# A change to a kernel

A Trainium2 kernel in raw Bass. Each change is traced through the code before it is run; then its result is given, and at the end why.

## The inputs

From the reference program:

~~~python
D_MODEL = 1024
BATCH = 1
SEQ = 1024
DEPTH = 1
DEC_BATCH = 8
DEC_SEQ = 8
PAST_LEN = 2048
PAGE_SIZE = 128
D_ATTN = D_MODEL // 2
D_CONV = D_MODEL - D_ATTN
HEAD_DIM = 64
N_HEADS = D_ATTN // HEAD_DIM
N_KV_HEADS = 2
KV_DIM = N_KV_HEADS * HEAD_DIM
WINDOW = 128
BLOCK = 128
CONV_WIDTH = 31
CONV_GROUPS = 8
MEM_LEN = 256
MEM_HEADS = 4
MEM_HEAD_DIM = D_MODEL // MEM_HEADS
N_GROUPS = 4
EXPERTS_PER_GROUP = 8
N_EXPERTS = N_GROUPS * EXPERTS_PER_GROUP
TOP_K = 2
D_EXPERT = D_MODEL // 4
D_IN = D_ATTN + 2 * KV_DIM + 2 * D_CONV
EPS = 1e-6
NEG_INF = -1e30
kernel_name = 'hymba_swa_conformer_hmoe_step'
~~~

The reference program's inputs, by name, type and shape:

~~~text
x_prompt: float32 [1, 1024, 1024]
x_sample: float32 [8, 8, 1024]
cache_swa_k: float32 [1, 8, 128, 2, 64]
cache_swa_v: float32 [1, 8, 128, 2, 64]
state_conv: float32 [1, 8, 30, 512]
cache_mem_k: float32 [1, 8, 256, 4, 256]
cache_mem_v: float32 [1, 8, 256, 4, 256]
mem_prompt: float32 [1, 256, 1024]
norm_mix_g: float32 [1, 1024]
w_in: float32 [1, 1024, 1792]
q_norm_g: float32 [1, 64]
k_norm_g: float32 [1, 64]
attn_sinks: float32 [1, 8]
conv_dw_w: float32 [1, 31, 512]
conv_dw_b: float32 [1, 512]
conv_ln_g: float32 [1, 512]
conv_ln_b: float32 [1, 512]
w_out: float32 [1, 1024, 1024]
norm_xa_g: float32 [1, 1024]
norm_mem_g: float32 [1, 1024]
w_mq: float32 [1, 1024, 1024]
w_mk: float32 [1, 1024, 1024]
w_mv: float32 [1, 1024, 1024]
mq_norm_g: float32 [1, 256]
mk_norm_g: float32 [1, 256]
w_mo: float32 [1, 1024, 1024]
norm_ffn_g: float32 [1, 1024]
w_router_group: float32 [1, 1024, 4]
b_router_group: float32 [1, 4]
w_router_expert: float32 [1, 1024, 32]
b_router_expert: float32 [1, 32]
w_exp_gate: float32 [1, 32, 1024, 256]
w_exp_up: float32 [1, 32, 1024, 256]
w_exp_down: float32 [1, 32, 256, 1024]
~~~

## The kernel

This version passes the check below. Parts that the changes do not touch are left out, as marked.

~~~python
import numpy as np
import concourse.bass as bass
from concourse import mybir
from contextlib import ExitStack
D = 1024
DC = D // 128
SEQ, DEC_B, DEC_T = 1024, 8, 8
NS = DEC_B * DEC_T
NTOK = SEQ + NS
HEADS, HD, KVH = 8, 64, 2
CONV, TAPS = 512, 31
CC = CONV // 128
PAST = TAPS - 1
DIN = 512 + 2 * 128 + 2 * CONV
MEM, MH, MHD = 256, 4, 256
NG, EPG = 4, 8
NE, FE = 32, 256
NT = 9
OVER = 16
NSLOT = NE + OVER
EPS = 1e-6
MASKED = 1e30
SCALE, MSCALE = HD ** -0.5, MHD ** -0.5
CONSTS = [("ident", 128), ("mean", 128), ("dist", 256), ("dist_s", 192), ("tri", 128), ("ones", 128),
          ("iota", 128), ("tri33", 33), ("tok", NT), ("thr", 8), ("o16", OVER)]
CAT = {}
# ... lines 27 to 30 left out
NCONST = _at
def shape_constants():
    c = np.zeros((128, NCONST), np.float32)
    p = np.arange(128)
    def put(name, v):
        c[:v.shape[0], CAT[name][0]:CAT[name][1]] = v
# ... lines 37 to 41 left out
    dc = 128 + (t % DEC_T)[:, None] - np.arange(128)[None, :]
# ... lines 43 to 47 left out
    put("iota", np.tile(p[None, :], (128, 1)))
# ... lines 49 to 54 left out
    put("thr", np.tile(128.0 * np.arange(1, 9)[None, :], (128, 1)))
    put("o16", np.tile(np.arange(OVER)[None, :], (128, 1)))
    return c
def rows_of(s):
    return NS if s == 0 else 128
def build(nc, i, o):
    f32 = mybir.dt.float32
    i32 = mybir.dt.int32
    ALU = mybir.AluOpType
    ACT = mybir.ActivationFunctionType
    X = mybir.AxisListType.X
    ctx = ExitStack()
    with ctx:
        def sb(name, cols, dt=f32, rows=128):
            return ctx.enter_context(nc.sbuf_tensor(name, [rows, cols], dt))
        def sem(name):
            return ctx.enter_context(nc.semaphore(name))
        W = sb("W", 38912)
        RIN, ROUT, RMQ, RMO = 0, 14336, 22528, 30720
        G = sb("G", 12800)
        cst = sb("cst", 256)
        ident, meanw = cst[:, 0:128], cst[:, 128:256]
# ... lines 77 to 82 left out
        LG = sb("LG", NT * 36)
        WR = sb("WR", DC * 36)
# ... lines 85 to 90 left out
        st = sb("st", 96)
        def view(base, off, *dims):
            n = int(np.prod(dims))
            v = base[:, off:off + n]
            if len(dims) == 2:
                return v.rearrange("p (a b) -> p a b", a=dims[0])
            if len(dims) == 3:
                return v.rearrange("p (a b c) -> p a b c", a=dims[0], b=dims[1])
            if len(dims) == 4:
                return v.rearrange("p (a b c d) -> p a b c d", a=dims[0], b=dims[1], c=dims[2])
            return v
# ... lines 102 to 107 left out
        MKT = view(G, 0, DC, MEM)
        MV = view(G, 2048, 2, D)
        XR = [view(G, 4096 + 1024 * r, D) for r in range(4)]
        Z = view(G, 8192, D)
        HT = view(G, 9216, DC, 128)
        QN = view(G, 10240, 512)
        QT = view(G, 10752, 4, 128)
        KT = [view(G, 11264 + 128 * r, 128) for r in range(3)]
        VV = [view(G, 11648 + 128 * r, 128) for r in range(3)]
        KN = view(G, 12032, 128)
        TMP = view(G, 12160, 512)
        LND = view(G, 12672, 128)
        S = view(W, RMO, HEADS, 256)
        PT = view(W, RMO + 2048, 2, HEADS, 128)
        PTS = view(W, RMO + 2048, 2, HEADS, NS)
        OT = view(W, RMO + 4096, 4, 128)
        CT = view(W, RMO + 4608, CC, 128)
        UT = [view(W, RMO + 5120 + 640 * r, CC, 160) for r in range(2)]
        UTS = view(W, RMO + 5120, CC, DEC_B, PAST + DEC_T)
        Y = [view(W, RMO + 6400, CC, NS if r == 0 else 128) if r == 0 else view(W, RMO + 6400 + 512 * (r % 2), CC, 128) for r in range(NT)]
        U = view(W, RMO + 7424, 512)
        DIST = view(W, RMO + 7936, 256)
        JUNK = view(W, RMO, D)
        MK_N = view(W, RMO + 1024, MH, MHD)
        GMK = view(W, RMO + 2048, MHD)
        STAGE = view(W, RMO + 2304, 128)
        DWS = view(W, RMO + 2432, CONV)
        SK = view(W, RMQ, DEC_B, 128)
        SV = view(W, RMQ + 1024, DEC_B, 128)
        SKT = view(W, RMQ + 2048, DEC_B, 128)
        QP = view(W, RMQ + 3072, DEC_B, 4, NS)
        SST = view(W, RMQ + 5120, 2, CONV)
        DIST_S = view(W, RMQ + 6144, 192)
        QN2 = view(G, 10240, MH, MHD)
        QT2 = view(G, 11264, DC, 128)
        S2 = view(W, ROUT, MH, MEM)
        PT2 = view(W, ROUT + 1024, 2, MH, 128)
        OT2 = view(W, ROUT + 2048, DC, 128)
# ... lines 146 to 148 left out
        MKB = [view(W, RIN + 2048 * r, 2, D) for r in range(2)]
        MVB = [view(W, RIN + 4096 + 2048 * r, 2, D) for r in range(2)]
        MKTB = view(W, RIN + 8192, DC, MEM)
        QP2 = view(W, RIN + 10240, DEC_B, DC, NS)
        SQ3 = view(W, ROUT + 6144, D)
        RC = G[:, 0:NCONST - CAT["tri"][0]]
        def rc(name):
            lo = CAT[name][0] - CAT["tri"][0]
            return RC[:, lo:lo + CAT[name][1] - CAT[name][0]]
        tri, ones, iota, tri33, tok, thr, o16 = (rc(n) for n in ("tri", "ones", "iota", "tri33", "tok", "thr", "o16"))
        _r = [512]
        def rt(*dims):
            v = view(G, _r[0], *dims)
            _r[0] += int(np.prod(dims))
            return v
# ... lines 164 to 168 left out
        RM, RA = RM3.rearrange("p t e -> p (t e)"), RA3.rearrange("p t e -> p (t e)")
        RTOT, R_CNT, R_GT, ROV, RBASE = rt(NE), rt(1), rt(8), rt(128), rt(33)
        R_RANK, R_EXP, R_BASE, R_FL, R_ROW = (rt(2 * NT) for _ in range(5))
        RG8, RE3, R_EID = rt(2 * NT, 8), rt(OVER, NE), rt(OVER)
        RR, RQ = view(G, 9216, 2 * NT, 128), view(G, 11520, 2 * NT, NSLOT)
        SLOT = [0, 6144, RMQ, RMO]
        WGU = [view(W, a, DC, 2 * FE) for a in SLOT]
        WD = [view(W, a + 4096, 2, D) for a in SLOT]
        ZG = [view(W, ROUT + 1024 * r, D) for r in range(2)]
        HG = [view(W, ROUT + 2048 + 1024 * r, DC, 128) for r in range(2)]
        YB = [view(W, ROUT + 4096 + 1024 * r, D) for r in range(2)]
        EB = [view(W, ROUT + 6144 + 256 * r, FE) for r in range(2)]
        AB = [view(W, ROUT + 6656 + 256 * r, FE) for r in range(2)]
        AT = [view(W, ROUT + 7168 + 256 * r, 2, 128) for r in range(2)]
        CX = [view(W, RIN + 1024 * r, D) for r in range(2)]
        CY = [view(W, RIN + 2048 + 1024 * r, D) for r in range(4)]
        CO = [view(W, RIN + 6144 + 1024 * r, D) for r in range(2)]
        B = [ctx.enter_context(nc.psum_tensor(f"bank{k}", [128, 512], f32)) for k in range(8)]
        x1_d = nc.dram_tensor("x1_scratch", [NTOK, D], f32).ap()
        x2_d = nc.dram_tensor("x2_scratch", [NTOK, D], f32).ap()
        z3_d = nc.dram_tensor("z3_scratch", [NTOK, D], f32).ap()
        y_d = nc.dram_tensor("y_scratch", [NSLOT * 128, D], f32).ap()
        xs_flat = i["x_sample"].rearrange("b t d -> (b t) d")
        xp_flat = i["x_prompt"].rearrange("b t d -> (b t) d")
        def tok_rows(t, s):
            return t[SEQ:NTOK, :] if s == 0 else t[(s - 1) * 128:s * 128, :]
        def x_rows(s):
            return xs_flat if s == 0 else xp_flat[(s - 1) * 128:s * 128, :]
        V_MIX, V_XA, V_MEM, V_FFN, V_DWB, V_LNG, V_LNB, V_GQ, V_MQ = 0, 8, 16, 24, 32, 36, 40, 44, 45
        NV = 47
        def ring(name, n):
            return [sem(f"{name}{r}") for r in range(n)]
        M = {n: sem(n) for n in """c_in small_in wmk_in wmv_in win_in wout_in wmq_in wmo_in dist_in wr_in skv_in rconst_in
# ... lines 202 to 209 left out
            mkb_used mvb_used
# ... lines 211 to 214 left out
        AFTER, ALIAS = {}, {}
# ... lines 216 to 271 left out
        mk_in, mv_in = ring("mkb_in", 2), ring("mvb_in", 2)
        wexp_in, zg_in, y_out = ring("wexp_in", 4), ring("zg_in", 2), ring("y_out", 2)
        cx_in, cy_in, co_out = ring("cx_in", 2), ring("cy_in", 4), ring("co_out", 2)
        def bc(ap, n, axis):
            if axis == 2:
                return ap[:, :, None].to_broadcast([ap.shape[0], ap.shape[1], n])
            return ap[:, None, :].to_broadcast([ap.shape[0], n, ap.shape[1]])
        def key_range(s):
            return (0, 192) if s == 0 else (128, 256) if s == 1 else (0, 256)
        def load_expert(eng, e, u, landed):
            if isinstance(e, int):
                g, up, dn = i["w_exp_gate"][0, e], i["w_exp_up"][0, e], i["w_exp_down"][0, e]
            else:
                g, up, dn = (i[n][0, bass.ds(e, 1)].rearrange("o a b -> (o a) b")
                             for n in ("w_exp_gate", "w_exp_up", "w_exp_down"))
            eng.dma_start(WGU[u][:, :, 0:FE], g.rearrange("(c p) n -> p c n", p=128)).then_inc(landed, 16)
            eng.dma_start(WGU[u][:, :, FE:2 * FE], up.rearrange("(c p) n -> p c n", p=128)).then_inc(landed, 16)
            eng.dma_start(WD[u], dn.rearrange("(c p) n -> p c n", p=128)).then_inc(landed, 16)
        def load_rows(eng, dst, src, landed):
            rows = src.rearrange("(c p) n -> p c n", p=128)
            for c in range(0, DC, 2):
                eng.dma_start(dst[:, c:c + 2, :], rows[:, c:c + 2, :]).then_inc(landed, 16)
        def store_out(sp, s):
            sp.wait_ge(M["co_ready"], s + 1)
            dst = o["y_s"].rearrange("b t d -> (b t) d") if s == 0 else o["y_p"][0, (s - 1) * 128:s * 128, :]
            sp.dma_start(dst, CO[s % 2][0:rows_of(s), :]).then_inc(co_out[s % 2], 16)
        block = ctx.enter_context(nc.Block())
        @block.sync
        def _(sp):
# ... lines 301 to 345 left out
            for it in range(NT + 2):
# ... lines 347 to 383 left out
                if s3 == 6 or s3 == 7:
                    s = s3 - 6
                    sp.wait_ge(x1_out[s], 32)
                    sp.dma_start(XR[s][0:rows_of(s), :], tok_rows(x1_d, s)).then_inc(x1_in[s], 16)
            sp.wait_ge(M["wo_done"], 2 * NT)
            sp.wait_ge(M["x_sq"], NT + 3)
            load_rows(sp, w_mo, i["w_mo"][0], M["wmo_in"])
            for b in range(2, DEC_B):
                sp.wait_ge(M["mkb_used"], b - 1)
                sp.dma_start(MKB[b % 2], i["cache_mem_k"][0, b].rearrange("(h p) e d -> p h (e d)", p=128)).then_inc(mk_in[b % 2], 16)
            for it in range(NT + 2):
                s1, s2, s3 = it, it - 1, it - 2
# ... lines 396 to 406 left out
                if s2 == 0:
                    for b in range(2, DEC_B):
                        sp.wait_ge(M["mvb_used"], b - 1)
                        sp.dma_start(MVB[b % 2], i["cache_mem_v"][0, b].rearrange("(h p) e d -> p h (e d)", p=128)).then_inc(mv_in[b % 2], 16)
# ... lines 411 to 413 left out
                if s2 == 2:
                    sp.wait_ge(M["mvb_used"], DEC_B)
                    for e in range(2):
                        load_expert(sp, e, e, wexp_in[e])
# ... lines 418 to 425 left out
            def store_y(n, u):
                sp.wait_ge(M["yb_readyA"], n + 1)
                sp.wait_ge(M["yb_readyD"], n + 1)
                if isinstance(n, int):
                    dst = y_d[n * 128:(n + 1) * 128, :]
                else:
                    dst = y_d[bass.ds(n * 128, 128), :]
                sp.dma_start(dst, YB[u % 2]).then_inc(y_out[u % 2], 16)
# ... lines 434 to 462 left out
        def _(pool):
# ... lines 464 to 466 left out
            def rsqrt(src, dst, rs_sem, mul):
                pool.tensor_scalar(dst, src, mul, EPS, ALU.mult, ALU.add).then_inc(M["mean_eps"], 1)
                means[0] += 1
                pool.wait_ge(M["mean_eps"], means[0])
                half = mhalf[0:dst.shape[0], 0:1].to_broadcast([dst.shape[0], dst.shape[1]])
                pool.tensor_tensor(dst, dst, half, ALU.pow).then_inc(M[rs_sem], 1)
            def norm_x(n, rows):
                pool.wait_ge(M["x_sq"], n + 1)
                rsqrt(st[0:rows, n % 2:n % 2 + 1], st[0:rows, 2 + n % 2:3 + n % 2], "x_rs", 1.0 / D)
# ... lines 476 to 496 left out
            norm_x(NT + 2, rows_of(0))
            pool.memset(QP2, 0.0).then_inc(M["qp2_zero"], 1)
            for it in range(NT + 2):
                s1, s2, s3 = it, it - 1, it - 2
# ... lines 501 to 510 left out
            def gather(col, landed, buf):
                pool.indirect_dma_start(out=buf, out_offset=None, in_=z3_d,
                                        in_offset=bass.IndirectOffsetOnAxis(ap=col, axis=0)).then_inc(landed, 16)
# ... lines 514 to 551 left out
        def _(pe):
# ... lines 553 to 558 left out
            def turn_z(n, rows):
                pe.wait_ge(M["z_ready"], n + 1)
                if n >= 1:
                    pe.wait_ge(M["ht_ready"], 2 * n)
                for half in range(2):
                    for c in range(4):
                        k = 4 * half + c
                        mm = pe.transpose(B[1 - half][:, c * 128:c * 128 + rows], Z[0:rows, k * 128:(k + 1) * 128], ident[0:rows, 0:rows])
                    mm.then_inc(M["zt_done"], 1)
            def project(bank, lo, hi, w, rows, at=0):
                for c in range(DC):
                    mm = pe.matmul(bank[0:rows, at:at + hi - lo], HT[:, c, 0:rows], w[:, c, lo:hi], start=(c == 0), stop=(c == DC - 1))
                return mm
            def ln_variance(s3):
                n3 = rows_of(s3)
                pe.wait_ge(M["ln_sq"], s3 + 1)
                for c in range(CC):
                    mm = pe.matmul(B[7][0:n3, 128:129], TMP[:, c * n3:(c + 1) * n3], meanw[:, 0:1], start=(c == 0), stop=(c == CC - 1))
                mm.then_inc(M["ln2_done"], 1)
            def ln_spread(s3):
                n3 = rows_of(s3)
                pe.wait_ge(M["ln_diag"], s3 + 1)
                pe.matmul(B[7][:, 256:256 + n3], meanw[0:n3, :], LND[0:n3, 0:n3], start=True, stop=True).then_inc(M["ln3_done"], 1)
# ... lines 582 to 609 left out
            for it in range(NT + 2):
# ... lines 611 to 737 left out
                if 0 <= s2 < NT:
                    if s3 >= 0:
                        pe.wait_ge(M["lnr_ready"], s3 + 1)
                    for half, (got, done) in enumerate((("ptA_ready", "pvA_done"), ("ptD_ready", "pvD_done"))):
# ... lines 742 to 749 left out
                        else:
                            for k, kt in enumerate(kts):
                                mm = pe.matmul(B[6 + half][:, :], VV[(s2 - 1 + kt) % 3], pt[:, kt, heads, :], start=(k == 0), stop=(k == len(kts) - 1))
                        mm.then_inc(M[done], 1)
            pe.wait_ge(M["x1_ready"], 2 * NT)
            for it in range(NT + 2):
                s1, s2, s3 = it, it - 1, it - 2
                if s1 < NT:
                    n1 = rows_of(s1)
                    if s1 >= 2:
                        pe.wait_ge(M["pt2A_ready"], AFTER["pt2A_ready"] + s1 - 1)
                        pe.wait_ge(M["pt2D_ready"], AFTER["pt2D_ready"] + s1 - 1)
                    if s1 >= 3:
                        pe.wait_ge(M["h3_ready"], 2 * (s1 - 2))
                    turn_z(s1 + NT + 2, n1)
                if 0 <= s2 < NT:
# ... lines 766 to 778 left out
                    if s2 == 0:
                        pe.wait_ge(M["qp2_ready"], AFTER["qp2_ready"] + DEC_B)
                        for b in range(DEC_B):
                            pe.wait_ge(mk_in[b % 2], 16 * (b // 2 + 1))
                            for mt in range(2):
                                for half, (got, done) in enumerate((("mkbA_ready", "mkb_tA"), ("mkbD_ready", "mkb_tD"))):
                                    if 2 * b + mt:
                                        pe.wait_ge(M[got], AFTER[got] + 2 * b + mt)
                                    for c in range(4):
                                        k = 4 * half + c
                                        mm = pe.transpose(B[4 + half][:, c * 128:(c + 1) * 128], MKB[b % 2][:, mt, k * 128:(k + 1) * 128], ident)
                                    mm.then_inc(M[done], 1)
                            pe.wait_ge(M["mkbA_ready"], AFTER["mkbA_ready"] + 2 * b + 2)
                            pe.wait_ge(M["mkbD_ready"], AFTER["mkbD_ready"] + 2 * b + 2)
                            for c in range(DC):
                                h = c // 2
                                mm = pe.matmul(B[2 + h // 2][0:n2, 256 * (h % 2):256 * (h % 2) + 256], QP2[:, b, c, :], MKTB[:, c, :],
                                               start=(b == 0 and c % 4 == 0), stop=(b == DEC_B - 1 and c % 4 == 3), skip_group_check=True)
                            mm.then_inc(M["mkb_used"], 1)
                        mm = None
                    else:
# ... lines 800 to 804 left out
                if s1 < NT:
# ... lines 806 to 808 left out
                    if s1 == 1:
                        pe.wait_ge(M["mkbA_ready"], AFTER["mkbA_ready"] + 2 * DEC_B)
                        pe.wait_ge(M["mkbD_ready"], AFTER["mkbD_ready"] + 2 * DEC_B)
                    for half in range(2):
                        project(B[4 + half], 512 * half, 512 * half + 512, w_mq, n1).then_inc(M["mq_done"], 1)
                if 0 <= s2 < NT:
                    pe.wait_ge(M["p2_ready"], AFTER["p2_ready"] + s2 + 1)
                    if s1 >= 3:
                        pe.wait_ge(M["h3_ready"], 2 * (s1 - 2))
                    for mt in range(2):
                        for h in range(MH):
                            mm = pe.transpose(B[mt][:, h * 128:h * 128 + n2], S2[0:n2, h, mt * 128:(mt + 1) * 128], ident[0:n2, 0:n2])
                        mm.then_inc(M["pt2A_done" if mt == 0 else "pt2D_done"], 1)
                    pe.wait_ge(M["pt2A_ready"], AFTER["pt2A_ready"] + s2 + 1)
                    pe.wait_ge(M["pt2D_ready"], AFTER["pt2D_ready"] + s2 + 1)
                    if s2 == 0:
                        for b in range(DEC_B):
                            pe.wait_ge(mv_in[b % 2], 16 * (b // 2 + 1))
                            cols = slice(b * DEC_T, (b + 1) * DEC_T)
                            for c in range(DC):
                                for mt in range(2):
                                    mm = pe.matmul(B[6 + c // 4][:, (c % 4) * 128 + b * DEC_T:(c % 4) * 128 + (b + 1) * DEC_T],
                                                   MVB[b % 2][:, mt, c * 128:(c + 1) * 128], PT2[:, mt, c // 2, cols], start=(mt == 0), stop=(mt == 1))
                            mm.then_inc(M["mvb_used"], 1)
                    else:
                        for c in range(DC):
                            for mt in range(2):
                                mm = pe.matmul(B[6 + c // 4][:, (c % 4) * 128:(c % 4) * 128 + 128], MV[:, mt, c * 128:(c + 1) * 128], PT2[:, mt, c // 2, :], start=(mt == 0), stop=(mt == 1))
                            if c % 4 == 3:
                                mm.then_inc(M["pv2A_done" if c == 3 else "pv2D_done"], 1)
                if 0 <= s3:
                    n3 = rows_of(s3)
# ... lines 841 to 875 left out
            def turn_rows(n, u, rows_in, count, banks=(0, 1)):
                pe.wait_ge(rows_in, count)
                for half in range(2):
                    for c in range(4):
                        k = 4 * half + c
                        mm = pe.transpose(B[half][:, c * 128:(c + 1) * 128], ZG[u][:, k * 128:(k + 1) * 128], ident)
                    yield mm
            def gate_up(u, par):
                for c in range(DC):
                    mm = pe.matmul(B[2 + par][:, :], HG[par][:, c, :], WGU[u][:, c, :], start=(c == 0), stop=(c == DC - 1))
                return mm
            def down(u, par):
                for half in range(2):
                    for c in range(2):
                        mm = pe.matmul(B[6 + half][:, :], AT[par][:, c, :], WD[u][:, c, 512 * half:512 * half + 512], start=(c == 0), stop=(c == 1))
                    yield mm
# ... lines 892 to 948 left out
        def _(act):
# ... lines 950 to 952 left out
            def sum_sq(n, rows, src):
                act.activation(JUNK[0:rows, :], src[0:rows, :], ACT.Square, accum_out=st[0:rows, n % 2:n % 2 + 1]).then_inc(M["x_sq"], 1)
# ... lines 955 to 1059 left out
            for it in range(NT + 2):
                s1, s2, s3 = it, it - 1, it - 2
                if 0 <= s3:
                    n3 = rows_of(s3)
                    act.wait_ge(M["x2_ready"], AFTER["x2_ready"] + 2 * s3 + 2)
                    act.activation(SQ2[0:n3, :], XR[s3 % 4][0:n3, :], ACT.Square, accum_out=st[0:n3, 40:41]).then_inc(M["z3_sq"], 1)
                if s2 == 0:
                    for b in range(DEC_B):
                        for mt in range(2):
                            act.wait_ge(M["mkb_tA"], AFTER["mkb_tA"] + 2 * b + mt + 1)
                            if b:
                                act.wait_ge(M["mkb_used"], b)
                            act.activation(MKTB[:, 0:4, mt * 128:(mt + 1) * 128], B[4][:, :].rearrange("p (c t) -> p c t", c=4), ACT.Copy).then_inc(M["mkbA_ready"], 1)
                if 0 <= s2 < NT:
                    n2 = rows_of(s2)
                    act.wait_ge(M["nm2_ready"], AFTER["nm2_ready"] + s2 + 1)
                    if s2 >= 1:
                        act.wait_ge(M["pt2D_done"], AFTER["pt2D_done"] + s2)
                    for h in range(MH):
                        act.activation(S2[0:n2, h, :], B[2 + h // 2][0:n2, 256 * (h % 2):256 * (h % 2) + 256], ACT.Exp, bias=st[0:n2, 50 + h:51 + h], scale=MSCALE,
                                       accum_out=st[0:n2, 58 + h:59 + h]).then_inc(M["s2_exp"], 1)
                    act.wait_ge(M["pt2A_done"], AFTER["pt2A_done"] + s2 + 1)
                    if s2 >= 1:
                        act.wait_ge(M["pv2D_done"], AFTER["pv2D_done"] + s2 - 1) if s2 >= 2 else act.wait_ge(M["mvb_used"], DEC_B)
                    act.activation(PT2[:, 0, :, 0:n2], B[0][:, :].rearrange("p (h t) -> p h t", h=4)[:, :, 0:n2], ACT.Copy).then_inc(M["pt2A_ready"], 1)
                    if s2 == 0:
                        act.wait_ge(M["mvb_used"], DEC_B)
                    else:
                        act.wait_ge(M["pv2A_done"], AFTER["pv2A_done"] + s2)
                        act.wait_ge(M["mo_done"], AFTER["mo_done"] + 2 * s2)
                    act.activation(OT2[:, 0:4, 0:n2], B[6][:, :].rearrange("p (c t) -> p c t", c=4)[:, :, 0:n2], ACT.Copy).then_inc(M["ot2A_ready"], 1)
# ... lines 1091 to 1108 left out
            def expert_step(n, u, first):
                p = u % 2
                act.wait_ge(M["gu_done"], n + 1)
                act.activation(EB[p], B[2 + p][:, 0:FE], ACT.Exp, scale=-1.0).then_inc(M["gu_exp"], 1)
                act.wait_ge(M["at_done"], n + 1)
                act.activation(AT[p], B[4 + p][:, 0:256].rearrange("p (c t) -> p c t", c=2), ACT.Copy).then_inc(M["at_ready"], 1)
                if not first:
                    act.wait_ge(y_out[p], (n // 2) * 16 if isinstance(n, int) else (n - u) * 8 + (u // 2) * 16)
                act.wait_ge(M["dn_done"], n * 2 + 1)
                act.activation(YB[p][:, 0:512], B[6][:, :], ACT.Copy).then_inc(M["yb_readyA"], 1)
# ... lines 1119 to 1135 left out
        def _(dve):
            steps = [0]
            def link(ins):
                steps[0] += 1
                ins.then_inc(M["dve"], 1)
                dve.wait_ge(M["dve"], steps[0])
            def gain(v, n, rows=128):
                return cvec[:, v:v + n][:, :, None].to_broadcast([128, n, rows])
            def norm_z(n, rows, src):
                dve.wait_ge(M["x_rs"], n + 1)
                if n >= 1:
                    dve.wait_ge(M["zt_done"], 2 * n)
                dve.tensor_scalar(Z[0:rows, :], src[0:rows, :], st[0:rows, 2 + n % 2:3 + n % 2], None, ALU.mult).then_inc(M["z_ready"], 1)
            def take_hT(n, rows, v):
                for half in range(2):
                    dve.wait_ge(M["zt_done"], 2 * n + half + 1)
                    src = B[1 - half][:, :].rearrange("p (c t) -> p c t", c=4)[:, :, 0:rows]
                    dve.tensor_tensor(HT[:, 4 * half:4 * half + 4, 0:rows], src, gain(v + 4 * half, 4, rows), ALU.mult).then_inc(M["ht_ready"], 1)
# ... lines 1154 to 1201 left out
            CUTS = [28, 44, 52, 64, 72]
# ... lines 1203 to 1337 left out
                    dve.tensor_copy(OT[64:128, :, 0:n2], B[7][64:128, 0:4 * n2].rearrange("p (j t) -> p j t", j=4)).then_inc(M["otD_ready"], 1)
            norm_z(NT + 2, rows_of(0), XR[0])
            for it in range(NT + 2):
# ... lines 1341 to 1345 left out
                if 0 <= s2 < NT:
# ... lines 1347 to 1354 left out
                    if s2 == 0:
                        dve.wait_ge(M["qp2_zero"], AFTER["qp2_zero"] + 1)
                        dve.wait_ge(M["q2T_ready"], AFTER["q2T_ready"] + 2)
                        for b in range(DEC_B):
                            cols = slice(b * DEC_T, (b + 1) * DEC_T)
                            dve.tensor_copy(QP2[:, b, :, cols], QT2[:, :, cols]).then_inc(M["qp2_ready"], 1)
                        for b in range(DEC_B):
                            for mt in range(2):
                                dve.wait_ge(M["mkb_tD"], AFTER["mkb_tD"] + 2 * b + mt + 1)
                                if b:
                                    dve.wait_ge(M["mkb_used"], b)
                                dve.tensor_copy(MKTB[:, 4:8, mt * 128:(mt + 1) * 128], B[5][:, :].rearrange("p (c t) -> p c t", c=4)).then_inc(M["mkbD_ready"], 1)
# ... lines 1367 to 1373 left out
                if 0 <= s2 < NT:
                    if s2 == 0:
                        dve.wait_ge(M["mkb_used"], DEC_B)
                    for half in range(2):
                        if s2:
                            dve.wait_ge(M["sc2_done"], AFTER["sc2_done"] + 2 * (s2 - 1) + half + 1)
                        a = dve.tensor_reduce(st[0:n2, 42 + 2 * half:44 + 2 * half], B[2 + half][0:n2, :].rearrange("p (h m) -> p h m", h=2), X, ALU.max)
                        a.then_inc(M["dve"], 1)
                        steps[0] += 1
                    dve.wait_ge(M["dve"], steps[0])
                    dve.tensor_scalar(st[0:n2, 50:54], st[0:n2, 42:46], -MSCALE, None, ALU.mult).then_inc(M["nm2_ready"], 1)
                    dve.wait_ge(M["s2_exp"], AFTER["s2_exp"] + 4 * s2 + 4)
                    link(dve.reciprocal(st[0:n2, 82:86], st[0:n2, 58:62]))
                    dve.tensor_tensor(S2[0:n2, :, :], S2[0:n2, :, :], bc(st[0:n2, 82:86], MEM, 2), ALU.mult).then_inc(M["p2_ready"], 1)
                    dve.wait_ge(M["pt2D_done"], AFTER["pt2D_done"] + s2 + 1)
                    if s2 == 1:
                        dve.wait_ge(M["mvb_used"], DEC_B)
                    if s2 >= 2:
                        dve.wait_ge(M["pv2D_done"], AFTER["pv2D_done"] + s2 - 1)
                    dve.tensor_copy(PT2[:, 1, :, 0:n2], B[1][:, :].rearrange("p (h t) -> p h t", h=4)[:, :, 0:n2]).then_inc(M["pt2D_ready"], 1)
                    if s2 == 0:
                        dve.wait_ge(M["mvb_used"], DEC_B)
                    else:
                        dve.wait_ge(M["pv2D_done"], AFTER["pv2D_done"] + s2)
                        dve.wait_ge(M["mo_done"], AFTER["mo_done"] + 2 * s2)
                    dve.tensor_copy(OT2[:, 4:8, 0:n2], B[7][:, :].rearrange("p (c t) -> p c t", c=4)[:, :, 0:n2]).then_inc(M["ot2D_ready"], 1)
                if 0 <= s3:
                    for half in range(2):
# ... lines 1402 to 1404 left out
                        src = B[half][:, :].rearrange("p (c t) -> p c t", c=4)[:, :, 0:n3]
                        dve.tensor_tensor(H3[:, 4 * half:4 * half + 4, 0:n3], src, gain(V_FFN + 4 * half, 4, n3), ALU.mult).then_inc(M["h3_ready"], 1)
                    dve.wait_ge(M["rt_done"], s3 + 1)
                    if s3 == 0:
# ... lines 1409 to 1434 left out
            def first_max(oh, key, x, top, n):
                link(dve.tensor_reduce(top, x, X, ALU.max))
                link(dve.tensor_tensor(key, x, bc(top, n, 2), ALU.is_equal))
                link(dve.tensor_tensor(key, key, bc(down8[:, 8 - n:8], NT, 1), ALU.mult))
                link(dve.tensor_reduce(RT9, key, X, ALU.max))
                link(dve.tensor_tensor(oh, key, bc(RT9, n, 2), ALU.is_equal))
# ... lines 1441 to 1510 left out
            def take_rows(banks, buf, done, count, ready):
                for half in range(2):
                    dve.wait_ge(done, count + half)
                    dve.tensor_tensor(buf[:, 4 * half:4 * half + 4, :], B[half][:, :].rearrange("p (c t) -> p c t", c=4), gain(V_FFN + 4 * half, 4), ALU.mult).then_inc(ready, 1)
            def activate(p, e, a, sems, base):
                dve.tensor_scalar(e, e, 1.0, None, ALU.add).then_inc(sems, 1)
                dve.wait_ge(sems, base + 1)
                dve.reciprocal(e, e).then_inc(sems, 1)
                dve.wait_ge(sems, base + 2)
                dve.tensor_tensor(e, B[2 + p][:, 0:FE], e, ALU.mult).then_inc(sems, 1)
                dve.wait_ge(sems, base + 3)
                return dve.tensor_tensor(a, B[2 + p][:, FE:2 * FE], e, ALU.mult)
            def expert_step(n, u, first, more1, more2):
                p = u % 2
                dve.wait_ge(M["gu_exp"], n + 1)
                if not first:
                    dve.wait_ge(M["at_done"], n - 1)
                activate(p, EB[p], AB[p], M["ex_chain"], n * 3).then_inc(M["ab_ready"], 1)
                if more2:
                    take_rows(None, HG[p], M["zt4_done"], n * 2 + 5, M["hg_ready"])
                if not first:
                    dve.wait_ge(y_out[p], (n // 2) * 16 if isinstance(n, int) else (n - u) * 8 + (u // 2) * 16)
                dve.wait_ge(M["dn_done"], n * 2 + 2)
                dve.tensor_copy(YB[p][:, 512:1024], B[7][:, :]).then_inc(M["yb_readyD"], 1)
# ... lines 1535 to 1565 left out
_INS = ["x_prompt", "x_sample", "cache_swa_k", "cache_swa_v", "state_conv", "cache_mem_k", "cache_mem_v", "mem_prompt",
# ... lines 1567 to 1570 left out
_OUTS = [("y_p", (1, SEQ, D)), ("y_s", (DEC_B, DEC_T, D)), ("swa_k_p", (1, 1, 128, KVH, HD)), ("swa_v_p", (1, 1, 128, KVH, HD)),
         ("conv_p", (1, 1, PAST, CONV)), ("mem_k", (1, 1, MEM, MH, MHD)), ("mem_v", (1, 1, MEM, MH, MHD)),
         ("swa_k_s", (1, DEC_B, 128, KVH, HD)), ("swa_v_s", (1, DEC_B, 128, KVH, HD)), ("conv_s", (1, DEC_B, PAST, CONV))]
def kernel(**inputs):
# ... lines 1575 to 1579 left out
    for name in _INS:
        a = np.ascontiguousarray(inputs[name])
        arrays["in_" + name] = a
        i[name] = nc.dram_tensor("in_" + name, a.shape, f32, kind="ExternalInput").ap()
    arrays["in_consts"] = shape_constants()
    i["consts"] = nc.dram_tensor("in_consts", (128, NCONST), f32, kind="ExternalInput").ap()
    for name, shape in _OUTS:
        o[name] = nc.dram_tensor("out_" + name, shape, f32, kind="ExternalOutput").ap()
# ... lines 1588 to 1591 left out
~~~

## The check

Each version is built for the chip and then run in the instruction-level simulator with its race detector on. The run must end, and the outputs must be finite and agree with the reference within bounds. A version can fail by a data race, a semaphore race, a deadlock, NaN or inf, wrong values, a read of memory that it has not written, or a refusal by the build. The simulator fills memory that was never written with NaN and refuses most reads of bytes that still belong to an earlier tile.

## Change 1, to the kernel above

~~~diff
--- before.py
+++ after.py
@@ -147,9 +147,12 @@
         H3 = view(W, ROUT + 4096, DC, 128)
         SQ2 = view(W, ROUT + 5120, D)
         MKB = [view(W, RIN + 2048 * r, 2, D) for r in range(2)]
-        MVB = [view(W, RIN + 4096 + 2048 * r, 2, D) for r in range(2)]
-        MKTB = view(W, RIN + 8192, DC, MEM)
-        QP2 = view(W, RIN + 10240, DEC_B, DC, NS)
+        MVB = [view(W, RIN + 4096 + 2048 * r, 2, D) for r in range(2)] + MKB
+        MKTB = [view(W, RIN + 8192 + 2048 * r, DC, MEM) for r in range(2)]
+        QP2 = view(W, RIN + 12288, DEC_B, DC, 32)
+        S2S = view(W, ROUT, 2, MEM)
+        OS = view(W, ROUT + 512, 2, MHD)
+        PTP = view(W, ROUT + 3072, 4, 4, 128)
         SQ3 = view(W, ROUT + 6144, D)
         RC = G[:, 0:NCONST - CAT["tri"][0]]
         def rc(name):
@@ -207,7 +210,7 @@
             skt_done skt_ready qp_zero qp_ready sst_done sst_ready
             sc_done s_ready nm_ready s_exp p_ready ptA_done ptD_done ptA_ready ptD_ready pvA_done pvD_done otA_ready otD_ready
             conv_tap halo ln1_done xc_ready ln_sq ln_diag ln3_done ln2_done lnr_ready ln_rs v_act ln_exp ct_ready wo_done x1_ready
-            mkb_used mvb_used
+            mkb_used mvb_used ptp_zero os_ready oT_done
             z3_sq z3_rs z3_ready z3_out z3t_done h3_ready rt_done lg_ready
             r_arg r_exp ex_chain r_pref route_ready
             idx_copied gather_go zt4_done hg_ready gu_done gu_exp ab_ready at_done at_ready dn_done yb_readyA yb_readyD
@@ -269,7 +272,7 @@
                 first = ALIAS[first]
             M[name] = M[first]
         x_in, x1_in, x1_out, x2_out = ring("x_in", 4), ring("x1_in", 4), ring("x1_out", 4), ring("x2_out", 4)
-        mk_in, mv_in = ring("mkb_in", 2), ring("mvb_in", 2)
+        mk_in, mv_in = ring("mkb_in", 2), ring("mvb_in", 4)
         wexp_in, zg_in, y_out = ring("wexp_in", 4), ring("zg_in", 2), ring("y_out", 2)
         cx_in, cy_in, co_out = ring("cx_in", 2), ring("cy_in", 4), ring("co_out", 2)
         def bc(ap, n, axis):
@@ -287,6 +290,13 @@
             eng.dma_start(WGU[u][:, :, 0:FE], g.rearrange("(c p) n -> p c n", p=128)).then_inc(landed, 16)
             eng.dma_start(WGU[u][:, :, FE:2 * FE], up.rearrange("(c p) n -> p c n", p=128)).then_inc(landed, 16)
             eng.dma_start(WD[u], dn.rearrange("(c p) n -> p c n", p=128)).then_inc(landed, 16)
+        def spread_pt(mt, b):
+            dst = PTP[:, 2 * mt:2 * mt + 2, b, :].rearrange("p g (h q) -> p g h q", h=MH)[:, :, :, DEC_T * b:DEC_T * b + DEC_T]
+            src = B[mt][:, 0:256].rearrange("p (g h q) -> p g h q", g=2, h=MH)[:, :, :, DEC_T * b:DEC_T * b + DEC_T]
+            return dst, src
+        def gather_ot(g):
+            src = B[7][:, 256 * g:256 * g + 256].rearrange("p (e h q) -> p e h q", e=2, h=MH)
+            return OT2.rearrange("p (h e) t -> p e h t", e=2)[:, :, :, 32 * g:32 * g + 32], src
         def load_rows(eng, dst, src, landed):
             rows = src.rearrange("(c p) n -> p c n", p=128)
             for c in range(0, DC, 2):
@@ -389,7 +399,8 @@
             sp.wait_ge(M["x_sq"], NT + 3)
             load_rows(sp, w_mo, i["w_mo"][0], M["wmo_in"])
             for b in range(2, DEC_B):
-                sp.wait_ge(M["mkb_used"], b - 1)
+                sp.wait_ge(M["mkb_tA"], AFTER["mkb_tA"] + 2 * b - 2)
+                sp.wait_ge(M["mkb_tD"], AFTER["mkb_tD"] + 2 * b - 2)
                 sp.dma_start(MKB[b % 2], i["cache_mem_k"][0, b].rearrange("(h p) e d -> p h (e d)", p=128)).then_inc(mk_in[b % 2], 16)
             for it in range(NT + 2):
                 s1, s2, s3 = it, it - 1, it - 2
@@ -406,8 +417,12 @@
                     sp.dma_start(XR[k], tok_rows(x1_d, it + 2)).then_inc(x1_in[k], 16)
                 if s2 == 0:
                     for b in range(2, DEC_B):
-                        sp.wait_ge(M["mvb_used"], b - 1)
-                        sp.dma_start(MVB[b % 2], i["cache_mem_v"][0, b].rearrange("(h p) e d -> p h (e d)", p=128)).then_inc(mv_in[b % 2], 16)
+                        if b < 4:
+                            sp.wait_ge(M["mkb_tA"], AFTER["mkb_tA"] + 2 * b + 10)
+                            sp.wait_ge(M["mkb_tD"], AFTER["mkb_tD"] + 2 * b + 10)
+                        else:
+                            sp.wait_ge(M["mvb_used"], b - 3)
+                        sp.dma_start(MVB[b % 4], i["cache_mem_v"][0, b].rearrange("(h p) e d -> p h (e d)", p=128)).then_inc(mv_in[b % 4], 16)
                 if 0 <= s2 < NT:
                     sp.wait_ge(M["x2_ready"], AFTER["x2_ready"] + 2 * s2 + 2)
                     sp.dma_start(tok_rows(x2_d, s2), XR[s2 % 4][0:rows_of(s2), :]).then_inc(x2_out[s2 % 4], 16)
@@ -496,6 +511,8 @@
                     norm_x(s1 + 3, rows_of(s1 + 1))
             norm_x(NT + 2, rows_of(0))
             pool.memset(QP2, 0.0).then_inc(M["qp2_zero"], 1)
+            pool.wait_ge(M["wo_done"], 2 * NT)
+            pool.memset(PTP, 0.0).then_inc(M["ptp_zero"], 1)
             for it in range(NT + 2):
                 s1, s2, s3 = it, it - 1, it - 2
                 if s3 >= 0:
@@ -751,6 +768,17 @@
                             for k, kt in enumerate(kts):
                                 mm = pe.matmul(B[6 + half][:, :], VV[(s2 - 1 + kt) % 3], pt[:, kt, heads, :], start=(k == 0), stop=(k == len(kts) - 1))
                         mm.then_inc(M[done], 1)
+            def turn_memory(b):
+                pe.wait_ge(mk_in[b % 2], 16 * (b // 2 + 1))
+                for mt in range(2):
+                    for half, (got, done) in enumerate((("mkbA_ready", "mkb_tA"), ("mkbD_ready", "mkb_tD"))):
+                        if b:
+                            pe.wait_ge(M[got], AFTER[got] + 2 * b + mt - 1)
+                        bank = B[(4 if mt == 0 else 0) + half]
+                        for c in range(4):
+                            k = 4 * half + c
+                            mm = pe.transpose(bank[:, c * 128:(c + 1) * 128], MKB[b % 2][:, mt, k * 128:(k + 1) * 128], ident)
+                        mm.then_inc(M[done], 1)
             pe.wait_ge(M["x1_ready"], 2 * NT)
             for it in range(NT + 2):
                 s1, s2, s3 = it, it - 1, it - 2
@@ -778,22 +806,18 @@
                         pe.wait_ge(M["x2_ready"], AFTER["x2_ready"] + 2 * s2)
                     if s2 == 0:
                         pe.wait_ge(M["qp2_ready"], AFTER["qp2_ready"] + DEC_B)
+                        pe.wait_ge(M["ht_ready"], 2 * (s1 + NT + 3))
+                        turn_memory(0)
                         for b in range(DEC_B):
-                            pe.wait_ge(mk_in[b % 2], 16 * (b // 2 + 1))
-                            for mt in range(2):
-                                for half, (got, done) in enumerate((("mkbA_ready", "mkb_tA"), ("mkbD_ready", "mkb_tD"))):
-                                    if 2 * b + mt:
-                                        pe.wait_ge(M[got], AFTER[got] + 2 * b + mt)
-                                    for c in range(4):
-                                        k = 4 * half + c
-                                        mm = pe.transpose(B[4 + half][:, c * 128:(c + 1) * 128], MKB[b % 2][:, mt, k * 128:(k + 1) * 128], ident)
-                                    mm.then_inc(M[done], 1)
+                            if b + 1 < DEC_B:
+                                turn_memory(b + 1)
                             pe.wait_ge(M["mkbA_ready"], AFTER["mkbA_ready"] + 2 * b + 2)
                             pe.wait_ge(M["mkbD_ready"], AFTER["mkbD_ready"] + 2 * b + 2)
-                            for c in range(DC):
-                                h = c // 2
-                                mm = pe.matmul(B[2 + h // 2][0:n2, 256 * (h % 2):256 * (h % 2) + 256], QP2[:, b, c, :], MKTB[:, c, :],
-                                               start=(b == 0 and c % 4 == 0), stop=(b == DEC_B - 1 and c % 4 == 3), skip_group_check=True)
+                            at = 256 * (b // 4)
+                            for dc in range(2):
+                                for h in range(MH):
+                                    mm = pe.matmul(B[2][32 * h:32 * h + 32, at:at + 256], QP2[:, b, 2 * h + dc, :], MKTB[b % 2][:, 2 * h + dc, :],
+                                                   start=(b % 4 == 0 and dc == 0), stop=(b % 4 == 3 and dc == 1), skip_group_check=True)
                             mm.then_inc(M["mkb_used"], 1)
                         mm = None
                     else:
@@ -816,20 +840,30 @@
                     if s1 >= 3:
                         pe.wait_ge(M["h3_ready"], 2 * (s1 - 2))
                     for mt in range(2):
-                        for h in range(MH):
-                            mm = pe.transpose(B[mt][:, h * 128:h * 128 + n2], S2[0:n2, h, mt * 128:(mt + 1) * 128], ident[0:n2, 0:n2])
+                        if s2 == 0:
+                            for g in range(2):
+                                mm = pe.transpose(B[mt][:, g * 128:(g + 1) * 128], S2S[:, g, mt * 128:(mt + 1) * 128], ident)
+                        else:
+                            for h in range(MH):
+                                mm = pe.transpose(B[mt][:, h * 128:h * 128 + n2], S2[0:n2, h, mt * 128:(mt + 1) * 128], ident[0:n2, 0:n2])
                         mm.then_inc(M["pt2A_done" if mt == 0 else "pt2D_done"], 1)
                     pe.wait_ge(M["pt2A_ready"], AFTER["pt2A_ready"] + s2 + 1)
                     pe.wait_ge(M["pt2D_ready"], AFTER["pt2D_ready"] + s2 + 1)
                     if s2 == 0:
                         for b in range(DEC_B):
-                            pe.wait_ge(mv_in[b % 2], 16 * (b // 2 + 1))
-                            cols = slice(b * DEC_T, (b + 1) * DEC_T)
-                            for c in range(DC):
-                                for mt in range(2):
-                                    mm = pe.matmul(B[6 + c // 4][:, (c % 4) * 128 + b * DEC_T:(c % 4) * 128 + (b + 1) * DEC_T],
-                                                   MVB[b % 2][:, mt, c * 128:(c + 1) * 128], PT2[:, mt, c // 2, cols], start=(mt == 0), stop=(mt == 1))
+                            pe.wait_ge(mv_in[b % 4], 16 * (b // 4 + 1))
+                            g = b // 4
+                            for mt in range(2):
+                                for h in range(MH):
+                                    mm = pe.matmul(B[6][32 * h:32 * h + 32, 256 * g:256 * g + 256], PTP[:, 2 * mt + g, b % 4, 32 * h:32 * h + 32],
+                                                   MVB[b % 4][:, mt, MHD * h:MHD * h + MHD],
+                                                   start=(b % 4 == 0 and mt == 0), stop=(b % 4 == 3 and mt == 1), skip_group_check=True)
                             mm.then_inc(M["mvb_used"], 1)
+                        pe.wait_ge(M["os_ready"], 1)
+                        for g in range(2):
+                            for dc in range(2):
+                                mm = pe.transpose(B[7][:, (2 * g + dc) * 128:(2 * g + dc + 1) * 128], OS[:, g, dc * 128:(dc + 1) * 128], ident)
+                        mm.then_inc(M["oT_done"], 1)
                     else:
                         for c in range(DC):
                             for mt in range(2):
@@ -1067,27 +1101,38 @@
                     for b in range(DEC_B):
                         for mt in range(2):
                             act.wait_ge(M["mkb_tA"], AFTER["mkb_tA"] + 2 * b + mt + 1)
-                            if b:
-                                act.wait_ge(M["mkb_used"], b)
-                            act.activation(MKTB[:, 0:4, mt * 128:(mt + 1) * 128], B[4][:, :].rearrange("p (c t) -> p c t", c=4), ACT.Copy).then_inc(M["mkbA_ready"], 1)
+                            if b >= 2:
+                                act.wait_ge(M["mkb_used"], b - 1)
+                            act.activation(MKTB[b % 2][:, 0:4, mt * 128:(mt + 1) * 128], B[4 if mt == 0 else 0][:, :].rearrange("p (c t) -> p c t", c=4), ACT.Copy).then_inc(M["mkbA_ready"], 1)
                 if 0 <= s2 < NT:
                     n2 = rows_of(s2)
                     act.wait_ge(M["nm2_ready"], AFTER["nm2_ready"] + s2 + 1)
                     if s2 >= 1:
                         act.wait_ge(M["pt2D_done"], AFTER["pt2D_done"] + s2)
-                    for h in range(MH):
+                    if s2 == 0:
+                        for g in range(2):
+                            act.activation(S2S[:, g, :], B[2][:, 256 * g:256 * g + 256], ACT.Exp, bias=st[:, 50 + g:51 + g], scale=MSCALE,
+                                           accum_out=st[:, 58 + g:59 + g]).then_inc(M["s2_exp"], 2)
+                    for h in range(MH if s2 else 0):
                         act.activation(S2[0:n2, h, :], B[2 + h // 2][0:n2, 256 * (h % 2):256 * (h % 2) + 256], ACT.Exp, bias=st[0:n2, 50 + h:51 + h], scale=MSCALE,
                                        accum_out=st[0:n2, 58 + h:59 + h]).then_inc(M["s2_exp"], 1)
                     act.wait_ge(M["pt2A_done"], AFTER["pt2A_done"] + s2 + 1)
                     if s2 >= 1:
                         act.wait_ge(M["pv2D_done"], AFTER["pv2D_done"] + s2 - 1) if s2 >= 2 else act.wait_ge(M["mvb_used"], DEC_B)
-                    act.activation(PT2[:, 0, :, 0:n2], B[0][:, :].rearrange("p (h t) -> p h t", h=4)[:, :, 0:n2], ACT.Copy).then_inc(M["pt2A_ready"], 1)
                     if s2 == 0:
-                        act.wait_ge(M["mvb_used"], DEC_B)
+                        act.wait_ge(M["ptp_zero"], 1)
+                        for b in range(4):
+                            dst, src = spread_pt(0, b)
+                            a = act.activation(dst, src, ACT.Copy)
+                        a.then_inc(M["pt2A_ready"], 1)
+                        act.wait_ge(M["oT_done"], 1)
+                        dst, src = gather_ot(0)
+                        act.activation(dst, src, ACT.Copy).then_inc(M["ot2A_ready"], 1)
                     else:
+                        act.activation(PT2[:, 0, :, 0:n2], B[0][:, :].rearrange("p (h t) -> p h t", h=4)[:, :, 0:n2], ACT.Copy).then_inc(M["pt2A_ready"], 1)
                         act.wait_ge(M["pv2A_done"], AFTER["pv2A_done"] + s2)
                         act.wait_ge(M["mo_done"], AFTER["mo_done"] + 2 * s2)
-                    act.activation(OT2[:, 0:4, 0:n2], B[6][:, :].rearrange("p (c t) -> p c t", c=4)[:, :, 0:n2], ACT.Copy).then_inc(M["ot2A_ready"], 1)
+                        act.activation(OT2[:, 0:4, 0:n2], B[6][:, :].rearrange("p (c t) -> p c t", c=4)[:, :, 0:n2], ACT.Copy).then_inc(M["ot2A_ready"], 1)
                 if s1 < NT:
                     n1 = rows_of(s1)
                     act.wait_ge(M["zt_done"], 2 * (s1 + NT + 3))
@@ -1357,13 +1402,13 @@
                         dve.wait_ge(M["q2T_ready"], AFTER["q2T_ready"] + 2)
                         for b in range(DEC_B):
                             cols = slice(b * DEC_T, (b + 1) * DEC_T)
-                            dve.tensor_copy(QP2[:, b, :, cols], QT2[:, :, cols]).then_inc(M["qp2_ready"], 1)
+                            dve.tensor_copy(QP2[:, b, :, DEC_T * (b % 4):DEC_T * (b % 4) + DEC_T], QT2[:, :, cols]).then_inc(M["qp2_ready"], 1)
                         for b in range(DEC_B):
                             for mt in range(2):
                                 dve.wait_ge(M["mkb_tD"], AFTER["mkb_tD"] + 2 * b + mt + 1)
-                                if b:
-                                    dve.wait_ge(M["mkb_used"], b)
-                                dve.tensor_copy(MKTB[:, 4:8, mt * 128:(mt + 1) * 128], B[5][:, :].rearrange("p (c t) -> p c t", c=4)).then_inc(M["mkbD_ready"], 1)
+                                if b >= 2:
+                                    dve.wait_ge(M["mkb_used"], b - 1)
+                                dve.tensor_copy(MKTB[b % 2][:, 4:8, mt * 128:(mt + 1) * 128], B[5 if mt == 0 else 1][:, :].rearrange("p (c t) -> p c t", c=4)).then_inc(M["mkbD_ready"], 1)
                 if 0 <= s3:
                     n3 = rows_of(s3)
                     dve.wait_ge(M["z3_rs"], s3 + 1)
@@ -1374,29 +1419,40 @@
                 if 0 <= s2 < NT:
                     if s2 == 0:
                         dve.wait_ge(M["mkb_used"], DEC_B)
-                    for half in range(2):
-                        if s2:
+                        link(dve.tensor_reduce(st[:, 42:44], B[2][:, :].rearrange("p (g m) -> p g m", g=2), X, ALU.max))
+                        dve.tensor_scalar(st[:, 50:52], st[:, 42:44], -MSCALE, None, ALU.mult).then_inc(M["nm2_ready"], 1)
+                        dve.wait_ge(M["s2_exp"], AFTER["s2_exp"] + 4)
+                        link(dve.reciprocal(st[:, 82:84], st[:, 58:60]))
+                        dve.tensor_tensor(S2S, S2S, bc(st[:, 82:84], MEM, 2), ALU.mult).then_inc(M["p2_ready"], 1)
+                        dve.wait_ge(M["pt2D_done"], AFTER["pt2D_done"] + 1)
+                        dve.wait_ge(M["ptp_zero"], 1)
+                        for b in range(4):
+                            dst, src = spread_pt(1, b)
+                            a = dve.tensor_copy(dst, src)
+                        a.then_inc(M["pt2D_ready"], 1)
+                        dve.wait_ge(M["mvb_used"], DEC_B)
+                        dve.tensor_copy(OS, B[6][:, :].rearrange("p (g d) -> p g d", g=2)).then_inc(M["os_ready"], 1)
+                        dve.wait_ge(M["oT_done"], 1)
+                        dst, src = gather_ot(1)
+                        dve.tensor_copy(dst, src).then_inc(M["ot2D_ready"], 1)
+                    else:
+                        for half in range(2):
                             dve.wait_ge(M["sc2_done"], AFTER["sc2_done"] + 2 * (s2 - 1) + half + 1)
-                        a = dve.tensor_reduce(st[0:n2, 42 + 2 * half:44 + 2 * half], B[2 + half][0:n2, :].rearrange("p (h m) -> p h m", h=2), X, ALU.max)
-                        a.then_inc(M["dve"], 1)
-                        steps[0] += 1
-                    dve.wait_ge(M["dve"], steps[0])
-                    dve.tensor_scalar(st[0:n2, 50:54], st[0:n2, 42:46], -MSCALE, None, ALU.mult).then_inc(M["nm2_ready"], 1)
-                    dve.wait_ge(M["s2_exp"], AFTER["s2_exp"] + 4 * s2 + 4)
-                    link(dve.reciprocal(st[0:n2, 82:86], st[0:n2, 58:62]))
-                    dve.tensor_tensor(S2[0:n2, :, :], S2[0:n2, :, :], bc(st[0:n2, 82:86], MEM, 2), ALU.mult).then_inc(M["p2_ready"], 1)
-                    dve.wait_ge(M["pt2D_done"], AFTER["pt2D_done"] + s2 + 1)
-                    if s2 == 1:
-                        dve.wait_ge(M["mvb_used"], DEC_B)
-                    if s2 >= 2:
-                        dve.wait_ge(M["pv2D_done"], AFTER["pv2D_done"] + s2 - 1)
-                    dve.tensor_copy(PT2[:, 1, :, 0:n2], B[1][:, :].rearrange("p (h t) -> p h t", h=4)[:, :, 0:n2]).then_inc(M["pt2D_ready"], 1)
-                    if s2 == 0:
-                        dve.wait_ge(M["mvb_used"], DEC_B)
-                    else:
+                            a = dve.tensor_reduce(st[0:n2, 42 + 2 * half:44 + 2 * half], B[2 + half][0:n2, :].rearrange("p (h m) -> p h m", h=2), X, ALU.max)
+                            a.then_inc(M["dve"], 1)
+                            steps[0] += 1
+                        dve.wait_ge(M["dve"], steps[0])
+                        dve.tensor_scalar(st[0:n2, 50:54], st[0:n2, 42:46], -MSCALE, None, ALU.mult).then_inc(M["nm2_ready"], 1)
+                        dve.wait_ge(M["s2_exp"], AFTER["s2_exp"] + 4 * s2 + 4)
+                        link(dve.reciprocal(st[0:n2, 82:86], st[0:n2, 58:62]))
+                        dve.tensor_tensor(S2[0:n2, :, :], S2[0:n2, :, :], bc(st[0:n2, 82:86], MEM, 2), ALU.mult).then_inc(M["p2_ready"], 1)
+                        dve.wait_ge(M["pt2D_done"], AFTER["pt2D_done"] + s2 + 1)
+                        if s2 >= 2:
+                            dve.wait_ge(M["pv2D_done"], AFTER["pv2D_done"] + s2 - 1)
+                        dve.tensor_copy(PT2[:, 1, :, 0:n2], B[1][:, :].rearrange("p (h t) -> p h t", h=4)[:, :, 0:n2]).then_inc(M["pt2D_ready"], 1)
                         dve.wait_ge(M["pv2D_done"], AFTER["pv2D_done"] + s2)
                         dve.wait_ge(M["mo_done"], AFTER["mo_done"] + 2 * s2)
-                    dve.tensor_copy(OT2[:, 4:8, 0:n2], B[7][:, :].rearrange("p (c t) -> p c t", c=4)[:, :, 0:n2]).then_inc(M["ot2D_ready"], 1)
+                        dve.tensor_copy(OT2[:, 4:8, 0:n2], B[7][:, :].rearrange("p (c t) -> p c t", c=4)[:, :, 0:n2]).then_inc(M["ot2D_ready"], 1)
                 if 0 <= s3:
                     for half in range(2):
                         dve.wait_ge(M["z3t_done"], 2 * s3 + half + 1)
~~~

### Trace

1. Inventory of hunks.
- Views: `MVB` gains the two `MKB` slots. `MKTB` becomes two slots. `QP2` shrinks to 32 columns and moves. `S2S`, `OS` and `PTP` are new in ROUT.
- Semaphores: `ptp_zero os_ready oT_done` are new, and `mv_in` has 4 entries.
- Helpers `spread_pt` and `gather_ot` are new.
- SP: K loads wait on `mkb_tA/tD`. V loads use `b % 4` with new waits.
- Pool: `memset(PTP)` after `wo_done`.
- PE: `turn_memory` uses banks 4, 5, 0, 1. Sample scores go to B[2] in 32-partition strips, values to B[6], and `OS` is transposed into B[7].
- ACT and DVE: double-buffered `MKTB` copies, new exp/normalise over `S2S`, spread into `PTP`, and gather from B[7] into `OT2`.

2. Layout in RIN. MKB covers 0..4096, MVB[0:2] 4096..8192, MKTB 8192..12288. QP2 is 8*8*32 = 2048 words at 12288..14336, which ends where RIN ends.
In ROUT, S2S covers 0..512, OS 512..1024, PT2 1024..2048, OT2 2048..3072, PTP 3072..5120. PTP covers H3 (4096..5120). The H3 write comes at s3 = 0, and DVE has passed `mvb_used` 8 one trip earlier, after the last PTP read. That overlap is ordered.

3. Does the PTP memset hit live `w_out`? It follows `pool.wait_ge(M["wo_done"], 2 * NT)`, the full count of the output projections. `wo_done` does not depend on later Pool work, so no cycle forms.

4. K loads. For b = 2 the waits are tA and tD at offset 2, meaning both mt trips of b = 0 are transposed. For b = 7 they are 12, which covers b = 5 in slot 1. These counts need PE, ACT, DVE and Pool progress and no later work of SP, so SP standing before its loop does not block them.

5. V loads. b = 2 goes to MVB[2] = MKB[0], last read for b = 6, and the count 2*2+10 = 14 covers it. b = 3 waits 16, covering b = 7. b = 4 waits `mvb_used` 1, and b = 7 waits 4, so slot 3 is free. PE waits `16 * (b // 4 + 1)`: 16 for b 0..3 and 32 for b 4..7. One DMA per slot is in flight.

6. `turn_memory`, bank reuse. mt = 0 uses B4/B5 and mt = 1 uses B0/B1. For b = 1, mt = 0 waits ready 1 and mt = 1 waits 2. For b = 7 they are 13 and 14, exactly the evacuations of b = 6. At b = 0 banks 0/1 held `turn_z` output, and the new `ht_ready` wait of 2*(s1+NT+3) covers that. The DVE line that calls `take_hT` in this loop is left out, so its place is not guessed.

7. Could the look-ahead deadlock? At b = 0 PE turns 1 and then multiplies 0, giving used 1. At b = 1 it turns 2. ACT and DVE wait used 1 before writing MKTB[0] for b = 2, already issued. At b = 6 PE turns 7, whose copies need used 6, reached by matmul 5. Every wait refers to earlier PE work.

8. Scores. The output is B[2][32h:32h+32, 256g:256g+256], lhsT is [128, 32] and rhs is [128, 256]. The Trainium skill's PSUM page says `first_mm` clears bits, not data, over bank × quadrant. Each h owns one quadrant, and dc = 0 comes first. b = 4 clears bits of a finished group while its data stays. QP2 rows for other batches are zero, so partition 32h + 8(b%4) + q holds the right score.

9. Softmax. DVE waits `mkb_used` 8, reduces [128, 2, 256], links, and scales. ACT adds 2 twice to `s2_exp`, reaching the required 4. The semaphore total stays 4, so the later offsets hold. S2S is normalised before `p2_ready`. The next trip's S2 write comes after ACT's `oT_done` and `pt2D_done` waits, so both S2S and OS have been read.

10. `spread_pt` views 256 columns as (g 2, h 4, q 32) and moves 8-column pieces into slot b. The rest is zero by `ptp_zero`, which both writers wait for. ACT reads B[0] and DVE reads B[1], different banks. Only the last of four copies increments; the skill gives these queues as strict FIFO, and the pieces are disjoint.

11. Values: B[6] strips use the same flag pattern, with mt = 0 starting at b%4 == 0. DVE waits `mvb_used` 8, copies to OS, and `os_ready` releases PE. The removed DVE wait at s2 == 1 is covered by this one at s2 == 0.

12. Gather arithmetic. B[7] column (2g+dc)*128 + 32h + 8j + q goes to OT2 chunk 2h+dc, token 32g + 8j + q. The values land correctly.

13. Who orders the two reads of B[7]? PE ends all four transposes with one `mm.then_inc(M["oT_done"], 1)`. ACT runs `act.wait_ge(M["oT_done"], 1)` and then reads B[7][:, 0:256] through `gather_ot(0)`. DVE runs `dve.wait_ge(M["oT_done"], 1)` and then reads B[7][:, 256:512] through `gather_ot(1)`. Both cover all 128 partitions, hence all four quadrants of one bank.
Before that wait ACT has finished its `PTP` work. DVE's OS copy is itself a prerequisite of `oT_done`, so both engines can start on the same increment. No wait on `ot2A_ready` stands in DVE before its copy, nor on `ot2D_ready` in ACT.
The skill's PSUM page states that ScalarE-read with VectorE-read on one bank × quadrant collides, even at disjoint columns. The earlier version had ACT read B[6] and DVE read B[7], so this sharing is new. The suspicion stays open and becomes the finding.

14. A second place: OT2 used to be split by chunks 0..3 and 4..7, and is now split by tokens. If PE consumes chunks 0..3 after `ot2A_ready` alone, it would read unwritten tokens. Those waits are left out, so nothing rests on them.

15. Weighing. Buffers, counts, flags and values hold in the printed lines. The remaining fault is the unordered pair of reads of bank 7 by ACT and DVE, released together by `oT_done`. The forecast is a PSUM bank conflict. The main doubt is whether the detector reports two reads of one bank.

Verdict before the run: it fails with a data race (chance of passing: 35 in 100).

### Result

The version failed with a data race.

~~~text
PsumBankConflict: PSUM bank conflict (core 0): Activation READ(bank7) and the earlier DVE READ(bank7) both use PSUM bank 7, partitions 0-31, and nothing orders them: the earlier instruction is DVE instruction #1601 and engine Activation is only synchronized with DVE instructions through #1600.
Prior Instruction I-8214 : DVE TensorCopy wait:S[oT_done]>=1 out=[dt.float32@W_set+16416:[[38912, 128], [128, 2], [256, 4], [1, 32]]] in=[dt.float32@bank7_set+256:[[512, 128], [1, 256]]]  update:S[otD_ready]++1
Current Instruction I-4703 : ACT Activation wait:S[oT_done]>=1 out=[dt.float32@W_set+16384:[[38912, 128], [128, 2], [256, 4], [1, 32]]] in=[dt.float32@bank7_set:[[512, 128], [1, 256]], 0, 1, 0] func=ActivationFunctionType.Copy  update:S[otA_ready]++1
~~~

## Trying a fix

Step 13 found this: DVE #1601 reads bank7 from column 256 and ACT's activation I-4703 reads it from column 0; both wait only for oT_done >= 1, and ACT is ordered with DVE only through #1600. A repair can put one gather after the other; ACT waiting for ot2D_ready supplies that.

~~~diff
--- before.py
+++ after.py
@@ -1127,4 +1127,5 @@
                         a.then_inc(M["pt2A_ready"], 1)
                         act.wait_ge(M["oT_done"], 1)
+                        act.wait_ge(M["ot2D_ready"], AFTER["ot2D_ready"] + 1)
                         dst, src = gather_ot(0)
                         act.activation(dst, src, ACT.Copy).then_inc(M["ot2A_ready"], 1)
~~~

The new count is reached by DVE's s2 == 0 gather, the named instruction, so ACT reads bank 7 only after it. That gather needs oT_done but no ACT gather, so no cycle forms. ot2A_ready then also implies both token halves of OT2 are written, which eases step 14's doubt. The remaining risks are the left-out offset AFTER["ot2D_ready"], likely built as for the other aliased names, and a later fault hidden by this one. Chance of passing: 78 in 100.

The patched version passed the check.

The pass confirms that ACT's wait on `ot2D_ready` gives the two bank 7 reads an order, and that no other fault shows in the simulator; the patched version was not run on a chip. The patch cures the fault. It gives up the overlap of the two final gathers, and `ot2A_ready` now comes after both. The try named the left-out offset as only likely; the pass fits it.

## Why change 1 failed

The rule that decides the case stands in the Trainium skill's PSUM page: two engines may not access one bank and 32-partition quadrant at once, two reads included. Before the change ACT read `B[6]` and DVE read `B[7]`, so neither needed to wait for the other.

A chip can meet this fault: that page measured ScalarE-read with VectorE-read collisions, ending in status 1004 and mostly wrong read data. This kernel on a chip is not run.

The trace in hindsight. The forecast was right, and step 13 decided it. The doubt in step 15, whether the detector reports two reads of one bank, is settled: it does.

Step 14 stays open for the version before the patch. In the patched version ACT's gather follows DVE's, so a wait on `ot2A_ready` alone would cover both token halves of `OT2`, and the pass does not tell which waits PE has in the left-out lines. Step 6 left the place of `take_hT` open as unprinted; the patch does not touch it, and the run found no fault there.

To carry over. When a change makes ScalarE and VectorE each evacuate part of a PSUM result, check which bank and quadrants each reads. If they share one and nothing orders the two reads, as when the same PE semaphore is all that releases them, disjoint columns do not make them safe. The same holds for any two of TensorE, ScalarE and VectorE on one bank and quadrant, writes included.
